# A change to a kernel

A Trainium2 kernel in Tile. Each change is traced through the code before it is run; then its result is given, and at the end why.

## The inputs

From the reference program:

~~~python
D_MODEL = 1024
BATCH = 1
SEQ = 512
DEPTH = 1
HEAD_DIM_A = 64
WIDTH_A = D_MODEL // 2
N_HEADS_A = WIDTH_A // HEAD_DIM_A
HEAD_DIM_B = 64
WIDTH_B = D_MODEL // 2
N_HEADS_B = WIDTH_B // HEAD_DIM_B
CONV_K = 5
CHUNK = 64
N_DIR = 2
N_GROUPS = 4
EXPERTS_PER_GROUP = 8
N_EXPERTS = N_GROUPS * EXPERTS_PER_GROUP
TOP_K = 2
D_EXPERT = D_MODEL // 4
N_MOD = 6
EPS = 1e-6
NEG_INF = -1e30
SPLIT_WIDTHS = (3 * WIDTH_A, WIDTH_A, 2 * N_DIR * N_HEADS_A,
                2 * WIDTH_B, WIDTH_B, WIDTH_B, 2 * N_DIR * N_HEADS_B, 2 * D_MODEL)
D_IN = sum(SPLIT_WIDTHS)
SPLIT_POINTS = tuple(sum(SPLIT_WIDTHS[: i + 1]) for i in range(len(SPLIT_WIDTHS) - 1))
kernel_name = "hybrid_gdn_mlstm_hiermoe_adaln"
~~~

The reference program's inputs, by name, type and shape:

~~~text
x: float32 [1, 512, 1024]
c: float32 [1, 1024]
ada_w: float32 [1, 1024, 6144]
ada_b: float32 [1, 6144]
norm_mix_g: float32 [1, 1024]
norm_ffn_g: float32 [1, 1024]
w_in: float32 [1, 1024, 6208]
gdn_conv_w: float32 [1, 5, 1536]
gdn_a_log: float32 [1, 2, 8]
gdn_dt_bias: float32 [1, 2, 8]
gdn_norm_g: float32 [1, 64]
mlstm_conv_w: float32 [1, 5, 1024]
mlstm_i_bias: float32 [1, 2, 8]
mlstm_f_bias: float32 [1, 2, 8]
mlstm_norm_g: float32 [1, 512]
w_branch_a: float32 [1, 512, 1024]
w_branch_b: float32 [1, 512, 1024]
w_out: float32 [1, 1024, 1024]
router_group: float32 [1, 1024, 4]
router_expert: float32 [1, 1024, 32]
w_gate: float32 [1, 32, 1024, 256]
w_up: float32 [1, 32, 1024, 256]
w_down: float32 [1, 32, 256, 1024]
final_norm_g: float32 [1024]
~~~

## The kernel

This version passes the check below. Parts that the changes do not touch are left out, as marked.

~~~python
from contextlib import ExitStack
from itertools import chain, islice
import concourse.bass as bass
import concourse.tile as tile
from concourse import mybir
F32 = mybir.dt.float32
F32R = mybir.dt.float32r
I32 = mybir.dt.int32
AF = mybir.ActivationFunctionType
OP = mybir.AluOpType
AX = mybir.AxisListType
PSUM = bass.MemoryType.PSUM
D, S, H, HD = 1024, 512, 8, 64
KD = D // 128
NT = S // 128
NCH = S // 64
NE, FE = 32, 256
EPS = 1e-6
NEG = -1e30
KEPT = ["ident", "blk64", "negf", "negb", "mskf", "mskb", "off32", "half32"]
GATE = ["anti", "tri64f", "tri64b", "tri128f", "tri128b", "sel0", "sel1", "last", "first"]
# ... lines 22 to 32 stand in the diff
    "bwh40": "v", "bwl00": "v", "bwl02": "v", "bwl03": "v", "bwl40": "v", "bwl41": "v", "ca0_0": "v", "ca0_3": "v",
    "ca1_0": "v", "ca1_2": "v", "ca1_3": "v", "cab0_1": "v", "cab0_3": "v", "cab1_0": "v", "cav2": "v", "cb3": "v",
    "cd0_0": "p", "cdb0_1": "p", "cdb0_3": "p", "cdv1": "p", "cdv2": "p", "cdv3": "p", "cxb0_3": "v", "cxb1_1": "v",
    "cxv1": "v", "cxv3": "v", "di01": "v", "di03": "a", "di12": "a", "di20": "a", "dn01": "g", "dn20": "g",
    "dn31": "g", "er00": "v", "er01": "v", "full0": "v", "full3": "g", "full4": "v", "full6": "v", "full7": "v",
# ... lines 38 to 59 left out
def make_consts():
# ... lines 61 to 64 left out
    m = {
# ... lines 66 to 75 left out
        "first": (i == 0) & (j >= 0),
# ... lines 77 to 83 left out
        "ones": np.ones((128, 128)),
        "slots": (j < 4) & (i // 32 == j) | (j == 4) * (i % 32) | (j == 5) * i,
    }
    return np.concatenate([np.asarray(m[k], np.float32) for k in CONSTS], axis=1)
def bcast_rows(ap_tensor, offset, n, parts=128):
    return bass.AP(tensor=ap_tensor, offset=offset, ap=[[0, parts], [1, n]])
# ... lines 90 to 94 left out
def _body(tc, nc, ctx, ins, out, consts_in):
    V, A, G, PE, DMA = nc.vector, nc.scalar, nc.gpsimd, nc.tensor, nc.sync
    x, w_in, ada_w = ins["x"][0], ins["w_in"][0], ins["ada_w"][0]
    pc = ctx.enter_context(tc.tile_pool(name="consts", bufs=1, side="left"))
# ... lines 99 to 101 left out
    psum = {"pool": stP.enter_context(tc.tile_pool(name="psum", bufs=1, space=PSUM)),
            "tags": {tag: (512, int(n)) for tag, n in zip(("acc", "m", "c"), eng("psum", "233", ["233", "242", "224", "323", "332"]))}}
    pdr = ctx.enter_context(tc.tile_pool(name="dram", bufs=1, space=bass.MemoryType.DRAM))
    uid = [0]
    def ps(tag, shape=None):
        uid[0] += 1
        n, b = psum["tags"][tag]
        return psum["pool"].tile([128, n], F32, name=f"ps_{tag}{uid[0]}", tag=tag, bufs=b)
    def dram(name, shape, dt=F32):
        return pdr.tile(shape, dt, name=name)
    ENGINE = {"v": V, "g": G}
    def nb(key, default, *choices):
        return eng("#" + key, default, (default,) + choices)
    def move(key, dst, src, scale=None, default="a", choices="av"):
        e = eng(key, default, choices)
        if e == "a":
            A.activation(dst, src, AF.Copy, **({} if scale is None else {"scale": scale}))
        elif scale is None:
            ENGINE[e].tensor_copy(dst, src)
        else:
            ENGINE[e].tensor_scalar(dst, src, scale, None, op0=OP.mult)
    def both(key, dst, a, b, op, default="v", choices="vg"):
        ENGINE[eng(key, default, choices)].tensor_tensor(dst, a, b, op=op)
    stS = ctx.enter_context(ExitStack())
    sm = stS.enter_context(tc.tile_pool(name="small", bufs=1, side="right"))
    rows = sm.tile([64, 128], F32, name="rows")
    DMA.dma_start(rows[56:64], ins["c"].rearrange("a (k p) -> (a k) p", p=128))
    DMA.dma_start(rows[0:48], ins["ada_b"].rearrange("a (k p) -> (a k) p", p=128))
    DMA.dma_start(rows[48:56], ins["norm_mix_g"].rearrange("a (k p) -> (a k) p", p=128))
    ident = pc.tile([128, 128], F32, name="ident")
    DMA.dma_start(ident, consts_in[:, 0:128])
    cst = sm.tile([128, len(KEPT) - 1, 128], F32, name="cst")
    C = {k: cst[:, i, :] for i, k in enumerate(KEPT[1:])}
    C["ident"] = ident
    def more_consts(pool, names):
        t = pool.tile([128, len(names), 128], F32, name="cst" + names[0])
        i0 = CONSTS.index(names[0])
        C.update({k: t[:, i, :] for i, k in enumerate(names)})
        return lambda: DMA.dma_start(t.rearrange("p a b -> p (a b)"), consts_in[:, i0 * 128:(i0 + len(names)) * 128])
    ones = pc.tile([128, 2], F32, name="ones2")
    V.memset(ones, 1.0)
    half = pc.tile([128, 16], F32, name="half")
    V.memset(half, -0.5)
    def rsqrt_small(dst, src, n):
        return G.tensor_tensor(dst, src, half[:src.shape[0], :n], op=OP.pow)
    cols = sm.tile([128, 64], F32, name="cols")
    pt = ps("m")
    PE.transpose(pt[:, :64], rows, C["ident"][:64, :64])
    V.tensor_copy(cols, pt[:, :64])
    cT = sm.tile([128, 8], F32, name="cT")
    th8 = sm.tile([128, 8], F32, name="th8")
# ... lines 153 to 158 stand in the diff
    hn_hi = ppr.tile([128, KD, S], F32R, name="hn_hi")
    hn_lo = ppr.tile([128, KD, S], F32R, name="hn_lo")
    cv = pr.enter_context(tc.tile_pool(name="conv", bufs=1, side="right"))
    stE = ctx.enter_context(ExitStack())
    load_gate_consts = more_consts(stE.enter_context(tc.tile_pool(name="gconst", bufs=1, side="right")), GATE)
    st1 = ctx.enter_context(ExitStack())
    s1 = st1.enter_context(tc.tile_pool(name="gtmp", bufs=1, side="right"))
# ... lines 166 to 168 left out
    p0 = st0.enter_context(tc.tile_pool(name="start", bufs=1, side="left"))
    xt = p0.tile([128, NT, D], F32, name="xt")
# ... lines 171 to 173 left out
    def load_w(src, n, name, first=False):
        raw = ppr.tile([128, KD, 128], F32, name=name + "_raw", tag="wraw", bufs=RAWP)
        for (s, o, m) in src:
            DMA.dma_start(raw[:, :, o:o + m], s.rearrange("(k p) n -> p k n", p=128))
        if not first:
            hi = ppr.tile([128, KD, 128], F32R, name=name + "_hi", tag="whi", bufs=nb("whi", 2, 3))
            lo = ppr.tile([128, KD, 128], F32R, name=name + "_lo", tag="wlo", bufs=nb("wlo", 2, 3))
        else:
            hi, lo = (pf.tile([128, KD, 128], F32R, name=f"{name}_{i}") for i in range(2))
        move("hi" + name, hi[:, :, :n], raw[:, :, :n], choices="avg")
        both("lo" + name, lo[:, :, :n], raw[:, :, :n], hi[:, :, :n].bitcast(F32), OP.subtract, "g")
# ... lines 185 to 193 left out
    adaw = {}
    def ada_load(q):
        adaw[q] = p0.tile([128, KD, 2, 256], F32, name=f"adaw{q}", tag="adaw", bufs=3)
        for b in range(2):
            c0 = b * D + q * 256
            DMA.dma_start(adaw[q][:, :, b], ada_w[:, c0:c0 + 256].rearrange("(k p) n -> p k n", p=128))
    times = {}
    def start(n):
        for ch in START[n]:
# ... lines 203 to 209 left out
    xnT = p0.tile([128, KD, S], F32, name="xnT")
    ss = p0.tile([128, NT], F32, name="ss")
    rst = p0.tile([128, NT], F32, name="rst")
    for t in range(NT):
        A.activation(xnT[:, 0:2].rearrange("p k s -> p (k s)"), xt[:, t], AF.Square, accum_out=ss[:, t:t + 1])
        V.tensor_scalar(ss[:, t:t + 1], ss[:, t:t + 1], 1.0 / D, EPS, op0=OP.mult, op1=OP.add)
        rsqrt_small(rst[:, t:t + 1], ss[:, t:t + 1], 1)
        move(f"xt{t}", xt[:, t], xt[:, t], rst[:, t:t + 1], choices="avg")
    for k in range(KD):
# ... lines 219 to 222 left out
    ab = sm.tile([128, 2, KD], F32, name="ab")
    ep = [ps(tag) for tag in [tag for tag in ("acc", "c", "m") for _ in range(psum["tags"][tag][1])][:5]]
    def early_part(i, q):
        (hi, lo), n = early[i]
        o = ep[i][:n]
        for k in (2 * q, 2 * q + 1):
            PE.matmul(o, hi[:, k, :n], hn_hi[:, k], start=(k == 0), stop=False)
            PE.matmul(o, hi[:, k, :n], hn_lo[:, k], start=False, stop=False)
            PE.matmul(o, lo[:, k, :n], hn_hi[:, k], start=False, stop=(k == KD - 1))
    in_order = ctx.enter_context(ExitStack())
# ... lines 233 to 248 stand in the diff
        V.scalar_tensor_tensor(ab[:, 1, k0:k0 + 2], ab[:, 1, k0:k0 + 2], 1.0,
                               cols[:, 48 + k0:50 + k0], op0=OP.add, op1=OP.mult)
        for k in (k0, k0 + 1):
            full = cv.tile([128, S], F32, name=f"full{k}", tag="cx", bufs=nb("cx", 2, 3))
            if eng(f"full{k}", "a", "avg") == "a":
                A.activation(full, xnT[:, k], AF.Identity, scale=ab[:, 1, k:k + 1], bias=ab[:, 0, k:k + 1])
# ... lines 255 to 258 left out
            both(f"hn{k}", hn_lo[:, k], full, hn_hi[:, k].bitcast(F32), OP.subtract, "v" if q == 3 else "g")
# ... lines 260 to 262 left out
    for nm, n in (("gdn_conv_w", 12), ("mlstm_conv_w", 8)):
        w = p0.tile([128, KD, 2, 256], F32, name="cwr" + nm, tag="adaw", bufs=3).rearrange("p k b n -> p (k b n)")
        DMA.dma_start(w[:5, 0:n * 128], ins[nm][0])
# ... lines 266 to 274 left out
    def proj_tile(c0):
# ... lines 276 to 279 left out
        p = ps("acc")
        for k in range(KD):
            PE.matmul(p, hi[:, k], hn_hi[:, k], start=(k == 0), stop=False)
            PE.matmul(p, hi[:, k], hn_lo[:, k], start=False, stop=False)
            PE.matmul(p, lo[:, k], hn_hi[:, k], start=False, stop=(k == KD - 1))
# ... lines 285 to 287 left out
    A.activation(gT, p[:64], AF.Copy)
# ... lines 289 to 294 left out
    for i, nm in enumerate(("gdn_dt_bias", "mlstm_f_bias", "mlstm_i_bias", "gdn_a_log")):
        a = ins[nm]
        DMA.dma_start(bias[:, i], bass.AP(tensor=a.tensor, offset=a.offset, ap=[[0, 128], [1, 16]]))
# ... lines 298 to 301 left out
    def bb(i, d):
        return bias[:, i, d * 8:d * 8 + 8].unsqueeze(1).to_broadcast([128, NT, H])
    for d in range(2):
# ... lines 305 to 307 left out
        A.activation(bet[:, d], gv[:, :, 0, d, 1], AF.Tanh, scale=0.5)
    V.tensor_scalar(zz[:, 1], zz[:, 1], -1.0, None, op0=OP.mult)
    V.tensor_scalar(bet, bet, 0.5, 0.5, op0=OP.mult, op1=OP.add)
# ... lines 311 to 313 left out
    A.activation(az, az, AF.Exp, scale=-1.0)
    ea = s1.tile([128, 16], F32, name="ea")
    A.activation(ea, bias[:, 3], AF.Exp)
    A.activation(az, az, AF.Ln, bias=1.0)
    V.scalar_tensor_tensor(zf, zf, 0.0, az, op0=OP.max, op1=OP.add)
    V.tensor_scalar(ea, ea, -1.0, None, op0=OP.mult)
    V.tensor_tensor(zz[:, 0], zz[:, 0], ea.rearrange("p (d h) -> p d h", d=2).unsqueeze(2).to_broadcast([128, 2, NT, H]),
# ... lines 321 to 327 left out
    for d, (t64, t128) in enumerate((("tri64f", "tri128f"), ("tri64b", "tri128b"))):
# ... lines 329 to 336 left out
    for c in range(2):
        p = ps("m")
        PE.matmul(p[:, :192], C[f"sel{c}"], y1.rearrange("p q d t h -> p (q d t h)"), start=True, stop=True)
        pv = p[:, :192].rearrange("p (qd t hp hh) -> p qd t hp hh", qd=6, t=NT, hp=4)
        for hh in range(2):
            pr_ = slice(hh * 64, hh * 64 + 64)
            dst = pk.rearrange("p q d hp (t c) -> p (q d) t hp c", c=2)
# ... lines 344 to 355 left out
    tmp = s1.tile([128, NT, 2, 16], F32, name="yrow")
# ... lines 357 to 383 left out
    def mlstm_scalars():
        st1 = ctx.enter_context(ExitStack())
        s1 = st1.enter_context(tc.tile_pool(name="mtmp", bufs=1, side="left"))
        apd = s1.tile([128, 2, NT, 40], F32, name="apd")
        G.memset(apd, 0.0)
        aa = sm.tile([128, 2, NT, H], F32, name="aa")
        V.tensor_tensor(aa, ii, yb, op=OP.subtract)
# ... lines 391 to 419 left out
        pv = p[:, :480].rearrange("p (k t c) -> p k t c", k=3, t=NT)
# ... lines 421 to 455 left out
        for _ in range(n):
# ... lines 457 to 463 left out
        A.activation(th, p, AF.Tanh, scale=0.5)
# ... lines 465 to 487 left out
        A.activation(th, ac, AF.Tanh, scale=0.5)
        sh = (lambda a: a.rearrange("p (n c) -> p n c", n=NCH)) if len(dst.shape) == 3 else (lambda a: a)
        V.scalar_tensor_tensor(dst, sh(th), 1.0, sh(ac), op0=OP.add, op1=OP.mult)
# ... lines 491 to 520 left out
    def gdn_pair(hp):
# ... lines 522 to 527 left out
        for j, col0 in ((0, 512), (1, 0)):
            p = proj_tile(col0 + hp * 128)
            nm = f"{j}_{hp}"
# ... lines 531 to 542 left out
        A.activation(nrm, nrm, AF.Exp, scale=-0.5)
# ... lines 544 to 575 left out
    def gdn_value(hp):
        p = proj_tile(1024 + hp * 128)
        nm = f"v{hp}"
# ... lines 579 to 584 left out
    for o in ORDER_A:
        if o == "x":
            mrow, aa, emt, ew, spb = mlstm_scalars()
# ... lines 588 to 592 left out
        for _ in g_:
# ... lines 594 to 642 left out
    pmd = stM.enter_context(tc.tile_pool(name="modw", bufs=1, side="right"))
# ... lines 644 to 649 left out
    def mod_chunk(q):
# ... lines 651 to 655 left out
        if way == "v":
            acc = pmd.tile([128, 256], F32, name=f"ac{q}", tag="ac", bufs=nb("ac", 1, 2))
# ... lines 658 to 671 left out
        if way != "v":
# ... lines 673 to 675 left out
            acc = wt[0][:, 0]
# ... lines 677 to 691 left out
    pb = stB.enter_context(tc.tile_pool(name="mlstm", bufs=1, side="right"))
# ... lines 693 to 695 left out
    def mlstm_pair(hp):
# ... lines 697 to 706 left out
        to = pb.tile([128, S], F32, name=f"to{hp}", tag="to", bufs=nb("to", 1, 2))
        A.activation(to, p, AF.Tanh, scale=0.5)
# ... lines 709 to 740 left out
        tot = pb.tile([128, 2, 2, NT, 65], F32, name=f"tot{hp}", tag="tot", bufs=nb("tot", 1, 2))
# ... lines 742 to 819 left out
        V.scalar_tensor_tensor(to, to, 1.0, p, op0=OP.add, op1=OP.mult)
# ... lines 821 to 829 left out
    def prep():
# ... lines 831 to 854 left out
        off = C["off32"][:, 0:64]
# ... lines 856 to 897 left out
    def scan():
        px_ = stC.enter_context(tc.tile_pool(name="scan", bufs=1, side="left"))
        z = None
        for s in range(NCH):
# ... lines 902 to 907 left out
            def rows(hh):
# ... lines 909 to 927 left out
            if s < NCH - 1:
                p = ps("c")
                pu = p.rearrange("p (d a j) -> p d a j", d=2, a=4)
# ... lines 931 to 983 left out
            p = ps("acc")
# ... lines 985 to 993 left out
    def first_branch():
        for hp in range(4):
# ... lines 996 to 1003 left out
            V.tensor_reduce(r, s2, axis=AX.X, op=OP.add)
            V.tensor_scalar(r, r, 1.0 / 64, EPS, op0=OP.mult, op1=OP.add)
            rsqrt_small(r, r, NCH)
            both(f"on{hp}", o, o, r.unsqueeze(2).to_broadcast([128, NCH, 64]), OP.mult)
            zv = zg.rearrange("p (n c) -> p n c", c=64)
            def gated(hh, n, m, res):
                z = zv[halves[hh], n:n + m]
                V.tensor_tensor(z, z, res, op=OP.mult)
            exchange(lambda n, both: oa[:, hp, n:min(n + 2, NCH)].rearrange("p n c -> p (n c)") if both
                     else oa[halves[1], hp, n], gated)
# ... lines 1014 to 1020 left out
    def operands():
        while stored and not unprojected[0]:
            i = stored.pop(0)
# ... lines 1024 to 1027 left out
    def second_branch():
        def merge(j, p):
# ... lines 1030 to 1033 left out
            both(f"yl{j}", yT[1][:, j], mg, yT[0][:, j].bitcast(F32), OP.subtract)
# ... lines 1035 to 1040 left out
    for c, n in (("p", 5), ("s", 8), ("g", 20), ("m", 28), ("d", 16)):
        for _ in range(n - ORDER_B.count(c) - ORDER_C.count(c) - (ORDER_A.count(c) if c == "g" else 0)):
# ... lines 1043 to 1046 left out
    hh = [pE.tile([128, 2, D], F32, name=f"h1{j}", tag="h1", bufs=2) for j in range(2)]
    h1 = [hh[t // 2][:, t % 2] for t in range(NT)]
    low = ctx.enter_context(tc.tile_pool(name="low", bufs=1, side="left"))
    LOW = {"la": 2}
    LOWQ = ("la", "la", "lb", "lc")
    stY = ctx.enter_context(ExitStack())
    pya = stY.enter_context(tc.tile_pool(name="yacc", bufs=1, side="left"))
    yacc = [h1[j // 2][:, j % 2 * S:j % 2 * S + S] for j in range(KD)]
# ... lines 1055 to 1060 left out
    for c in "mgfd":
        while take(todo[c], 1):
            pass
# ... lines 1064 to 1068 left out
    yT = [pY.tile([128, KD, S], F32R, name=f"yT{i}") for i in range(2)]
    modb = pY.tile([128, D], F32, name="modb")
    DMA.dma_start(modb, bass.AP(tensor=mdr.tensor, offset=mdr.offset + 2 * D, ap=[[0, 128], [1, D]]))
    pO = stY.enter_context(tc.tile_pool(name="outw", bufs=1, side="left"))
    def load_out():
        raws = []
        for q in range(4):
            raw = low.tile([128, 2, 512], F32, name=f"wor{q}", tag=LOWQ[q], bufs=LOW.get(LOWQ[q], 1))
            DMA.dma_start(raw, ins["w_out"][0][q * 256:q * 256 + 256, 0:512]
                          .rearrange("(k p) n -> p k n", p=128))
            raws.append(raw)
        return raws
    def out_weights(raws):
        w = []
        for q, raw in enumerate(raws):
# ... lines 1084 to 1086 left out
            both(f"wol{q}", lo, raw, hi.bitcast(F32), OP.subtract, "g")
            w.append((hi, lo))
        return w
    for _ in chain(operands(), second_branch()):
        pass
    wo = [out_weights(load_out())]
    for t in range(NT):
# ... lines 1094 to 1100 stand in the diff
    stW = ctx.enter_context(ExitStack())
    pw = stW.enter_context(tc.tile_pool(name="expw", bufs=1, side="right"))
    RAW = 9
    EXTRA = 4
    def weight_tile(nm):
        return pw.tile([128, 2048], F32, name="wr" + nm, tag="wraw", bufs=RAW)
    def load_part(r, e, c):
        if c == 2:
            DMA.dma_start(r.rearrange("p (e k n) -> p e k n", e=1, k=2), ins["w_down"][0, e].rearrange("e (k p) n -> p e k n", p=128))
        else:
            for b, nm in enumerate(("w_gate", "w_up")):
                DMA.dma_start(r[:, b * 1024:b * 1024 + 1024], ins[nm][0, e]
                              .rearrange("e (p k) n -> p (e k n)", p=128)[:, c * 1024:c * 1024 + 1024])
    WTS = {}
    h1d = dram("h1d", [S, D])
    order = []
# ... lines 1117 to 1122 stand in the diff
            return weight_tile(nm)
        pool, tag, n = ((pwx, "wx", EXTRA) if j < RAW + EXTRA else (pE, "h1", 2) if j < PLACES - 1 else (pw3, "w3", 1))
        return pool.tile([128, 2048], F32, name="wr" + nm, tag=tag, bufs=n)
    def load_ahead(limit):
        while len(WTS) < min(limit, len(order)):
# ... lines 1128 to 1134 stand in the diff
    G.iota(iot, pattern=[[1, 256]], base=0, channel_multiplier=0, allow_small_or_imprecise_dtypes=True)
    slots = kept([128, 8], "slots")
    zero = kept([128, 32], "zero")
    V.memset(zero, 0.0)
    acol = kept([128, 2, KD], "acol")
    DMA.dma_start(acol, mdr[0:2].rearrange("i (p k) -> p i k", p=128))
    ss = kept([128, NT], "ss2")
    e12 = kept([128, NT, 2, 4, 8], "e12")
# ... lines 1143 to 1148 stand in the diff
    pgr = kept([128, NT], "pgr")
    wv = kept([128, 2, NT], "wv")
    off = kept([128, NT + 1, 32], "off")
    V.memset(off[:, 0], 0.0)
    cslot, oslot = (kept([128, 32], nm) for nm in ("cslot", "oslot"))
# ... lines 1154 to 1157 left out
    rw = prl.tile([128, KD, 36], F32, name="rw")
# ... lines 1159 to 1172 left out
    mcol = prl.tile([128, 2, KD], F32, name="mcol")
    V.tensor_copy(mcol.rearrange("p i k -> p (i k)"), p[:, :16])
    rws = prl.tile([128, KD, 36], F32, name="rws")
    V.tensor_tensor(rws, rw, mcol[:, 1].unsqueeze(2).to_broadcast([128, KD, 36]), op=OP.mult)
    rwt = prl.tile([128, 36], F32, name="rwt")
    V.tensor_reduce(rwt, rws.rearrange("p k n -> p n k"), axis=AX.X, op=OP.add)
    V.tensor_tensor(rw, rw, mcol[:, 0].unsqueeze(2).to_broadcast([128, KD, 36]), op=OP.mult)
    p = ps("m")
    PE.matmul(p[:, :36], C["ones"], rwt, start=True, stop=True)
# ... lines 1182 to 1187 left out
    V.tensor_scalar(rev, iot[:, 0:32], -1.0, 64.0, op0=OP.mult, op1=OP.add)
    V.tensor_scalar(modb, modb, 0.5, None, op0=OP.mult)
    pcnt = ps("m")
    trir, onesr = (prt.tile([128, 128], F32R, name=nm) for nm in ("trir", "onesr"))
    A.activation(trir, C["tri128s1"], AF.Copy)
    A.activation(onesr, C["ones"], AF.Copy)
# ... lines 1194 to 1206 left out
    def norm_scale(t):
        sc = ss[:, t:t + 1]
        V.tensor_scalar(sc, s2[:, 1, t:t + 1], s2[:, 0, t:t + 1], 1.0 / D, op0=OP.add, op1=OP.mult)
        rsqrt_small(sc, sc, 1)
    def split_x(t, pool, tags, bufs):
        xv = h1[t].rearrange("q (p k) -> q k p", k=KD)
        hi, lo = (pool.tile([128, 1024], F32R, name=f"x{i}_{t}", tag=tags[i], bufs=bufs[i])
                  .rearrange("q (k p) -> q k p", k=KD) for i in range(2))
        if t < 2:
            full = prl.tile([128, 1024], F32, name=f"xf{t}").rearrange("q (k p) -> q k p", k=KD) if t == 0 else xf[0]
            xf.append(full)
            A.activation(full, xv, AF.Copy, scale=ss[:, t:t + 1])
            A.activation(hi, full, AF.Copy)
            G.tensor_tensor(lo, full, hi.bitcast(F32), op=OP.subtract)
        else:
            A.activation(hi, xv, AF.Copy, scale=ss[:, t:t + 1])
            yield
            V.scalar_tensor_tensor(lo, xv, ss[:, t:t + 1], hi.bitcast(F32), op0=OP.mult, op1=OP.subtract)
        xs[t] = hi, lo
        yield
    def choose(t):
        def small(shape, name, dt=F32):
            return prt.tile(shape, dt, name=f"{name}_{t}", tag=name, bufs=2)
# ... lines 1230 to 1235 left out
        gq, gi, q, at = small([128, 4], "gq"), small([128, 1], "gi"), small([128, 32], "q"), small([128, 1], "at")
        V.tensor_reduce(gmx[:, t:t + 1], gl, axis=AX.X, op=OP.max)
        yield
        V.scalar_tensor_tensor(gq, gl, gmx[:, t:t + 1], rev[:, 0:4], op0=OP.is_ge, op1=OP.mult)
        yield
        V.tensor_reduce(gi, gq, axis=AX.X, op=OP.max)
# ... lines 1242 to 1271 left out
        for _ in main:
# ... lines 1273 to 1275 left out
        for _ in others:
            pass
    def rank(t, es):
# ... lines 1279 to 1288 left out
        V.tensor_reduce(rowf, row, axis=AX.X, op=OP.add)
# ... lines 1290 to 1296 left out
    def project(c, t, part, p):
        ts = slice(t * 128, t * 128 + 128)
        for k in part:
# ... lines 1300 to 1302 left out
            PE.matmul(p, yT[1][:, k, ts], hi[:, k % 2], start=False, stop=(k == KD - 1))
    def residual(c, t, p, E, lead=0):
        for _ in range(lead):
            yield
        cs_ = slice(c * 512, c * 512 + 512)
# ... lines 1308 to 1314 left out
    in_order.enter_context(tc.manual_schedule(engines={mybir.EngineType.PE, mybir.EngineType.Activation,
                                                       mybir.EngineType.DVE, mybir.EngineType.Pool}))
    hT, es, ohs, xs, parts, xf = {}, {}, {}, {}, {}, []
    def out_split(q):
# ... lines 1319 to 1321 left out
        both(f"ol{q}", lo, raw, hi.bitcast(F32), OP.subtract, "g" if q == 1 else "v")
        wo[1].append((hi, lo))
    wo.append([])
    for i in range(2 * NT):
        (c, t), (c1, t1) = divmod(i, NT), divmod(i - 1, NT)
        p = ps("acc")
# ... lines 1328 to 1335 left out
        if c and t >= 2:
            rank(t - 2, es[t - 2])
# ... lines 1338 to 1341 left out
        if c1 == 0 and i >= 1:
            V.tensor_scalar(s2[:, 0, t1:t1 + 1], s2[:, 0, t1:t1 + 1], D * EPS, None, op0=OP.add)
            V.tensor_copy(lg[:, t1], pl[:, t1 * 36:t1 * 36 + 36])
        res = residual(c, t, p, ENGINE[eng(f"res{c}{t}", "v" if t == NT - 1 else "g", "vg")])
        if c and t >= 1:
            others = [res]
            if t >= 2:
                cx = columns(t - 2), split_x(t - 2, low, ("la", ("lb", "lc")[t - 2]), (2, 1))
                others += cx
            if t == NT - 1:
                last2 = choose(t - 1)
                for _ in range(3):
                    next(last2)
# ... lines 1355 to 1363 left out
    xall = pm.tile([128, KD, 2 * S + SEG], F32, name="xall")
    banks = [0]
    def bank(t, k2):
        p = ps(("c", "c", "acc", "c", "acc")[banks[0] % 5])
# ... lines 1368 to 1372 left out
    def dispatch(t, engines, ready=(), part=range(4)):
        for k2, engine in zip(part, engines):
            p = ready[k2] if k2 in ready else bank(t, k2)
            for k in range(2):
# ... lines 1377 to 1380 left out
                else:
                    A.activation(xo, po, AF.Identity, scale=acol[:, 0, kk:kk + 1], bias=acol[:, 1, kk:kk + 1])
                yield
    pwx = stX.enter_context(tc.tile_pool(name="expw2", bufs=1, side="left"))
    load_ahead(RAW + EXTRA)
    ready = {}
    pwd = None
    def route_dispatch():
        for t in range(NT):
# ... lines 1390 to 1396 stand in the diff
            yield
    def route_columns():
        for t in range(2, NT):
            yield from columns(t)
    def route_ranks():
        for t in range(2, NT):
            rank(t, es[t])
            yield
    def route_counts():
        pv = pcnt[:, 0:384].rearrange("p (t e) -> p t e", t=NT)
        V.tensor_copy(cnt, pv[:, :, 32:64])
        yield
        V.scalar_tensor_tensor(base, cnt, -1.0, pv[:, :, 64:96], op0=OP.mult, op1=OP.add)
        yield
# ... lines 1411 to 1416 stand in the diff
        V.tensor_tensor(ge, lg[:, :, 0:4], gmx.unsqueeze(2).to_broadcast([128, NT, 4]), op=OP.subtract)
        yield
    def route_zero():
        G.memset(xall[:, :, 2 * S:], 0.0)
        yield
    def route_scale():
        norm_scale(NT - 1)
        yield
    def route_logits_in():
        nonlocal pwd
        hT[1, NT - 1] = logits_in(NT - 1, 1)
        stT.close()
        pwd = stX.enter_context(tc.tile_pool(name="expd", bufs=1, side="left"))
        yield
# ... lines 1431 to 1437 stand in the diff
        next(steps[ch], None)
    run(*steps.values())
    stR.close()
    stP.close()
    psum["pool"] = ctx.enter_context(tc.tile_pool(name="psum2", bufs=1, space=PSUM))
# ... lines 1443 to 1445 left out
    px = stX.enter_context(tc.tile_pool(name="expx", bufs=1, side="left"))
    gt2 = px.tile([128, 768], F32, name="gt2")
    for i, (n, w) in enumerate(((64, 512), (64, 512), (32, 256), (32, 256), (32, 256), (32, 256))):
        r, c, o = ((i, 0, i * 512) if i < 2 else (i - 2, 512, (i - 2) * 256))
        DMA.dma_start(gt2[r * n:r * n + n, c:c + w], bass.AP(tensor=mdr.tensor, offset=mdr.offset + 3 * D + o, ap=[[0, n], [1, w]]))
    ybuf = dram("ybuf", [2 * S, D])
# ... lines 1452 to 1458 stand in the diff
        vs = nc.values_load_multi_w_load_instructions(
            cols, engines=[mybir.EngineType.Activation], min_val=0, max_val=2 * S,
            skip_runtime_bounds_check_because=skip)[1]
        for t in range(NT):
            o = slice(t * SEG, t * SEG + SEG)
            if len(vs) > NT:
# ... lines 1465 to 1472 stand in the diff
                if n == 64:
                    for b in range(2):
                        PE.matmul(p[64 * b:64 * b + 64, 0:256], xg[:, kk, 0:64], r[:, b], **f)
# ... lines 1476 to 1511 stand in the diff
                                    in_=y, in_offset=None, bounds_check=parts * 2 * S - 1, oob_is_err=False).ins
    def t32(nm, n=32):
        return px.tile([128, n], F32, name=nm)
    jcol, pcol = slots[:, 4:5], slots[:, 5:6]
# ... lines 1516 to 1532 stand in the diff
            for j in range(2, parts):
# ... lines 1534 to 1543 stand in the diff
            V.tensor_tensor(big, src, slots[:, 0:NT].unsqueeze(2).to_broadcast([128, NT, 32]), op=OP.mult)
            yield
            V.tensor_reduce(dst, big.rearrange("p t e -> p e t"), axis=AX.X, op=OP.add)
            yield
        V.tensor_tensor(big, local, base, op=OP.subtract)
        yield
        V.tensor_tensor(big, big, off[:, 0:NT], op=OP.add)
        yield
        V.tensor_tensor(big, big, first.unsqueeze(1).to_broadcast([128, NT, 32]), op=OP.add)
# ... lines 1553 to 1557 left out
        rowf = tmp[:, 0:NT * 2]
        V.tensor_reduce(rowf, e2.rearrange("p t i e -> p (t i) e"), axis=AX.X, op=OP.add)
# ... lines 1560 to 1564 left out
        V.tensor_reduce(pgr, ge, axis=AX.X, op=OP.add)
        yield
        V.tensor_tensor(e21, m12[:, :, 1], m12[:, :, 0], op=OP.subtract)
# ... lines 1568 to 1578 left out
        V.tensor_tensor(wv[:, 1], wv[:, 0], e21, op=OP.mult)
        yield
        V.tensor_reduce(most, cnt.rearrange("p t e -> p e t"), axis=AX.X, op=OP.max)
        yield
        V.tensor_scalar(bstart, most, float(SEG), None, op0=OP.is_gt)
# ... lines 1584 to 1589 stand in the diff
            V.scalar_tensor_tensor(bend, most, float(SEG * b), bend, op0=OP.is_gt, op1=OP.add)
            yield
        V.tensor_tensor(bstart, bstart, bend, op=OP.mult)
        yield
        V.tensor_tensor_scan(bend, bstart, zero, 0.0, op0=OP.add, op1=OP.add)
        yield
        V.tensor_tensor(bstart, bend, bstart, op=OP.subtract)
        yield
# ... lines 1598 to 1614 stand in the diff
        if 0 <= l < NE - 2:
# ... lines 1616 to 1637 stand in the diff
    DMA.dma_start(fg, bass.AP(tensor=ins["final_norm_g"].tensor, offset=ins["final_norm_g"].offset, ap=[[0, 128], [1, D]]))
    rr = [pw.tile([128, 2048], F32, name=f"rr{t}", tag="wraw", bufs=RAW).rearrange("p (i d) -> p i d", i=2) for t in range(NT)]
    hb = [pw.tile([128, 2048], F32, name=f"hb{j}", tag="wraw", bufs=RAW).rearrange("p (t d) -> p t d", t=2) for j in range(2)]
    for j in range(2):
        DMA.dma_start(hb[j], h1d[j * 256:j * 256 + 256].rearrange("(t p) d -> p t d", p=128))
    nblk = nc.values_load(nvi[0:1, 0:1], min_val=0, max_val=NV, skip_runtime_bounds_check_because=skip)
    with tc.For_i(0, nblk, 1) as i:
        num = t32("num", 1)
        V.tensor_copy(num, iot[:, bass.ds(i, 1)])
        one = most
        V.tensor_scalar(one, bend, num, None, op0=OP.is_le)
        ef = t32("ef", 1)
        V.tensor_reduce(ef, one, axis=AX.X, op=OP.add)
        ei = px.tile([128, 1], I32, name="ei")
        V.tensor_scalar(ei, ef, float(NE - 1), None, op0=OP.min)
        V.tensor_scalar(one, iot[:, 0:32], ef, None, op0=OP.is_equal)
        def of_expert(nm, table):
            v = t32(nm, 1)
            V.tensor_tensor(tmp, one, table, op=OP.mult)
            V.tensor_reduce(v, tmp, axis=AX.X, op=OP.add)
            return v
        b0 = of_expert("b0", bstart)
        V.tensor_tensor(b0, num, b0, op=OP.subtract)
        V.tensor_scalar(b0, b0, float(SEG), None, op0=OP.mult)
        jj = t32("jj", 1)
        V.tensor_tensor(jj, jcol, b0, op=OP.add)
        V.tensor_tensor(big, base, one.unsqueeze(1).to_broadcast([128, NT, 32]), op=OP.mult)
        c0 = t32("c0", NT)
        V.tensor_reduce(c0, big, axis=AX.X, op=OP.add)
        V.scalar_tensor_tensor(c0, iot[:, 0:NT], 256.0, c0, op0=OP.mult, op1=OP.add)
        ci = px.tile([128, NT], I32, name="ci")
        V.tensor_scalar(ci, c0, b0, 2.0 * S, op0=OP.add, op1=OP.min)
        ix = px.tile([128, 1], I32, name="ixv")
        far = of_expert("far", cslot)
        V.tensor_scalar(far, far, jj, 4096.0, op0=OP.is_le, op1=OP.mult)
        for nm, table in (("r0", oslot), ("r1", first)):
            V.tensor_tensor(far, far, of_expert(nm, table), op=OP.add)
        V.tensor_tensor(ix, far, jj, op=OP.add)
        ev = nc.values_load(ei[0:1, 0:1], engines=[mybir.EngineType.SP], min_val=0, max_val=NE - 1,
                            skip_runtime_bounds_check_because=skip)
        raw = [weight_tile(f"v_{c}") for c in range(3)]
        for c in range(3):
            load_part(raw[c], bass.ds(ev, 1), c)
        gtv = pwx.tile([128, 2048], F32, name="gtv", tag="wx", bufs=EXTRA)[:, 0:D]
        DMA.dma_start(gtv, bass.AP(tensor=mdr.tensor, offset=mdr.offset + 3 * D, ap=[[0, 128], [1, D]]))
        x_in = low.tile([128, KD, NT * SEG], F32, name="xgv", tag="lc", bufs=1)
        expert_in(ci[0:1], x_in)
        pu = ps("m")
        for kk in range(KD):
            r = raw[kk // 4].rearrange("p (b k n) -> p b k n", b=2, k=4)[:, :, kk % 4]
            PE.matmul(pu.rearrange("q (b n) -> q b n", b=2), x_in[:, kk], r, start=(kk == 0), stop=(kk == KD - 1))
        act = low.tile([128, KD, NT * SEG], F32, name="actv", tag="lb", bufs=1).rearrange("p k n -> p (k n)")[:, 0:FE]
        A.activation(act, pu[:, 0:FE], AF.Tanh, scale=0.5)
        V.scalar_tensor_tensor(act, act, 1.0, pu[:, 0:FE], op0=OP.add, op1=OP.mult)
        V.tensor_tensor(act, act, pu[:, FE:2 * FE], op=OP.mult)
# ... lines 1693 to 1695 left out
        atv = pwd.tile([128, KD, XW], F32, name="atv", tag="dh", bufs=1).rearrange("p k n -> p (k n)")[:, 0:256]
        A.activation(atv, p[:, 0:256], AF.Copy)
        p = ps("d")
        for j in range(2):
            for c in range(2):
                PE.matmul(p[:, c * 512:(c + 1) * 512], atv[:, j * 128:j * 128 + 128],
                          raw[2][:, j * D + c * 512:j * D + (c + 1) * 512], start=(j == 0), stop=(j == 1))
        y = low.tile([128, D], F32, name="yv", tag="la", bufs=2)
        V.tensor_tensor(y, p, gtv, op=OP.mult)
        write(y, ix)
    for t in range(NT):
        for i in range(2):
            G.indirect_dma_start(out=rr[t][:, i], out_offset=None, in_=ybuf,
                                 in_offset=bass.IndirectOffsetOnAxis(ap=rowi[:, t, i:i + 1], axis=0))
    s4 = t32("s4", 2)
    hv = [hb[t // 2][:, t % 2] for t in range(NT)]
    ctx.enter_context(tc.manual_schedule(engines={mybir.EngineType.Activation, mybir.EngineType.DVE,
                                                  mybir.EngineType.Pool}))
    def add(t, i, c=slice(0, D)):
        V.scalar_tensor_tensor(hv[t][:, c], rr[t][:, i, c], wv[:, i, t:t + 1], hv[t][:, c], op0=OP.mult, op1=OP.add)
    def scale(t):
        sc = ss[:, t:t + 1]
        V.tensor_scalar(sc, sc, 1.0 / D, EPS, op0=OP.mult, op1=OP.add)
        rsqrt_small(sc, sc, 1)
    def store(t, ap, c=slice(0, D)):
        DMA.dma_start(out[0, t * 128:(t + 1) * 128, c], ap)
    last = NT - 1
    for t in range(last):
        add(t, 0)
        if t:
            scale(t - 1)
            A.activation(rr[t - 1][:, 0], hv[t - 1], AF.Copy, scale=ss[:, t - 1:t])
# ... lines 1728 to 1774 left out
~~~

## The check

Each version is built for the chip and then run in the instruction-level simulator with its race detector on. The run must end, and the outputs must be finite and agree with the reference within bounds. A version can fail by a data race, a semaphore race, a deadlock, NaN or inf, wrong values, a read of memory that it has not written, or a refusal by the build. The simulator fills memory that was never written with NaN and refuses most reads of bytes that still belong to an earlier tile. Tile gives a tile its slot at its first write; tiles of one tag take their slots in the order in which the code first writes them, while other ready work may be reordered; a deadlock over slots is found when the kernel is built. The race detector takes semaphore waits and drains, with what follows from them, as order. Queue order serves between TensorE's matmuls and transposes, except in the row-tile case below; on another engine it does not order a compute instruction's write after an earlier compute instruction's read, whatever the distance. It also counts as data races, when nothing orders them, two engines on one PSUM bank and 32-partition quadrant, reads included; two matmuls from different row tiles of one tiling mode into one bank and quadrant; and two Pool instructions in which different Q7 cores both read or both write the same 16 partitions, the cores being counted from each operand's start partition. A wait on an engine's compute instruction covers its earlier compute instructions. Most reads of SBUF or PSUM bytes last written under another tensor's name are refused, padding included.

## Change 1, to the kernel above

~~~diff
--- before.py
+++ after.py
@@ -22,11 +22,11 @@
 ROUTE = ["tri128s1", "ones", "slots"]
 CONSTS = KEPT + GATE + ROUTE
 NCONST = 128 * len(CONSTS)
-START = "a|awwwqaq2011aq200q210|w|123w433|4|344".split("|")
+START = "aa|awwqaqwq01201201q20|w|123w433|4|344".split("|")
 ORDER_A = "00001011x111222434530375236323672"
 ORDER_B = "dggggggggggggmggmppppdmddmpmmgmsdgsmdmmgdsmdmmsddmdsmdmsmddgsmdmgmmdmsmgm"
 ORDER_C = "ffmffbmmffbbfbmf"
-ROUTE_ORDER = "cBccccckLckDckBcDcscccSkcDDDOcCSCDDDrCSDXKDCKDCCCCKDCCCCDKCCYCDCCCDrDXKYDKDKZDGKTDDTDDDTTDDDDDDDD"
+ROUTE_ORDER = "cBccccckLXckDckBcDcsccckcDDDOXcCCDDDrCDKDCYKDCCCCKDCCCCDKCCCDCCCDrDYKDKDKZDKTTTDTGDTDTDTDTDDDDDD"
 GORDER = list(range(4,20))+list(range(4))
 CHOICE = {
     "#cb": 2, "#dn": 3, "#ib": 2, "#iq": 3, "#kq": 3, "#mb": 2, "#mu": 3, "#rn": 3, "bh5": "v", "bh6": "v",
@@ -153,6 +153,13 @@
     A.activation(th8, cols[:, 56:64], AF.Tanh, scale=0.5)
     V.scalar_tensor_tensor(cT, th8, 1.0, cols[:, 56:64], op0=OP.add, op1=OP.mult)
     V.tensor_scalar(cT, cT, 0.5, None, op0=OP.mult)
+    quarter = pc.tile([128, 1], F32, name="quarter")
+    V.memset(quarter, 0.0)
+    for j in range(4):
+        V.memset(quarter[32 * j:32 * j + 1], 1.0)
+    def condition(p, w, k0, n):
+        for j in range(4):
+            PE.matmul(p[32 * j:32 * j + 32, 0:n], cT[:, k0 + j:k0 + j + 1].to_broadcast([128, 32]), w(k0 + j), start=(k0 == 0), stop=(k0 + 4 == KD))
     gg = sm.tile([128, 4, NCH, 64], F32, name="gg")
     pr = ctx.enter_context(ExitStack())
     ppr = pr.enter_context(tc.tile_pool(name="proj", bufs=1, side="right"))
@@ -233,16 +240,15 @@
     in_order.enter_context(tc.manual_schedule(engines={mybir.EngineType.PE}))
     def modulation(q):
         p = ps("m")
+        for k0 in (0, 4):
+            condition(p, lambda k: adaw[q][:, k].rearrange("p b n -> p (b n)"), k0, 512)
         acc = p0.tile([128, 2, 256], F32, name=f"adac{q}", tag="adac", bufs=2)
-        for k in range(KD):
-            if k == 0:
-                V.tensor_scalar(acc, adaw[q][:, k], cT[:, k:k + 1], None, op0=OP.mult)
-            else:
-                V.scalar_tensor_tensor(acc, adaw[q][:, k], cT[:, k:k + 1], acc, op0=OP.mult, op1=OP.add)
+        A.activation(acc.rearrange("p b n -> p (b n)"), p, AF.Copy)
+        p = ps("m")
         for b in range(2):
             for j in range(2):
                 PE.matmul(p[:, b * 2 + j:b * 2 + j + 1], acc[:, b, j * 128:(j + 1) * 128],
-                          ones[:, 0:1], start=True, stop=True)
+                          quarter, start=True, stop=True)
         k0 = 2 * q
         V.tensor_tensor(ab[:, :, k0:k0 + 2], p[:, 0:4].rearrange("p (b j) -> p b j", b=2),
                         cols[:, 0:16].rearrange("p (b k) -> p b k", b=2)[:, :, k0:k0 + 2], op=OP.add)
@@ -1094,7 +1100,8 @@
         DMA.dma_start(h1[t], x[t * 128:t * 128 + 128])
     pr.close()
     stS.close()
-    CAP = 96
+    CAP, NARROW = 96, 64
+    FIXED, WIDE = 8, 9
     SEG = 32
     NV = 2 * (2 * S // SEG)
     pk = ctx.enter_context(tc.tile_pool(name="routed", bufs=1, side="right"))
@@ -1117,6 +1124,7 @@
     for e in range(NE + 1):
         order += ([(e, 0), (e, 1)] if e < NE else []) + [(e - 1, 2)] * (e > 0)
     PLACES = RAW + EXTRA + 3
+    which = {}
     def slot(nm, i):
         j = i % PLACES
         if j < RAW:
@@ -1128,7 +1136,10 @@
             i = len(WTS)
             e, c = order[i]
             WTS[e, c] = slot(f"{e}_{c}", i)
-            load_part(WTS[e, c], slice(e, e + 1), c)
+            if e >= FIXED and e not in which:
+                which[e] = nc.values_load(eid[0:1, e:e + 1], engines=[mybir.EngineType.SP], min_val=0, max_val=NE - 1,
+                                          skip_runtime_bounds_check_because="a permutation of the experts")
+            load_part(WTS[e, c], slice(e, e + 1) if e < FIXED else bass.ds(which[e], 1), c)
     def kept(shape, name, dt=F32):
         return pk.tile(shape, dt, name=name)
     iot = kept([128, 256], "iot")
@@ -1143,6 +1154,9 @@
     cnt = kept([128, NT, 32], "cnt")
     base = kept([128, NT, 32], "base")
     local = kept([128, NT, 32], "local")
+    eid = kept([128, 32], "eid", I32)
+    colsp = kept([128, 32, 2 * NT], "colsp", I32)
+    G.memset(colsp[0:1], 0)
     cols = kept([128, 32, 2 * NT], "cols", I32)
     ge, e21 = kept([128, NT, 4], "ge"), kept([128, NT], "e21")
     m12 = kept([128, NT, 2], "m12")
@@ -1390,7 +1404,7 @@
             yield from dispatch(t, [eng(f"di{t}{k2}", dflt, "av") for k2, dflt in enumerate(("aaav", "aava", "vava", "vava")[t])],
                                 ready if t == 0 else ())
     def route_input(t):
-        yield from split_x(t, *((low, ("la", "lb"), (2, 1)) if t < NT - 1 else (pwd, ("dh", "dl"), (1, 1))))
+        yield from split_x(t, *((low, ("la", "lb"), (2, 1)) if t == NT - 1 else (pwd, ("dh", "dl"), (1, 1))))
     def route_banks():
         for k2 in (0, 1):
             ready[k2] = bank(0, k2)
@@ -1411,6 +1425,11 @@
         V.scalar_tensor_tensor(cols.rearrange("p e t -> p t e")[:, 0:NT], iot[:, 0:NT].unsqueeze(2).to_broadcast([128, NT, 32]), 256.0,
                                base, op0=OP.mult, op1=OP.add)
         yield
+        for t in range(NT):
+            V.tensor_tensor(off[:, t + 1], off[:, t], cnt[:, t], op=OP.add)
+            yield
+        V.tensor_scalar(cols.rearrange("p e t -> p t e")[:, NT:], off[:, 0:NT], float(CAP), None, op0=OP.min)
+        yield
         V.tensor_copy(local, pv[:, :, 0:32])
         yield
     def route_groups():
@@ -1431,7 +1450,7 @@
     def route_logits_out():
         logits_out(NT - 1, 1, hT[1, NT - 1])
         yield
-    steps = {"S": iter(()), "B": route_banks(), "L": route_logits_in(), "O": route_logits_out(), "s": route_scale(),
+    steps = {"B": route_banks(), "L": route_logits_in(), "O": route_logits_out(), "s": route_scale(),
              "c": last2, "k": cx[0], "D": route_dispatch(), "X": route_input(NT - 2), "Y": route_input(NT - 1), "r": route_ranks(), "C": choose(NT - 1),
              "K": route_columns(), "T": route_counts(), "G": route_groups(), "Z": route_zero()}
     for ch in ROUTE_ORDER:
@@ -1452,7 +1471,7 @@
     skip = "the tables are built on the chip from counts that add up to 2*S"
     XW = CAP + SEG
     xin = [pool.tile([128, KD, XW], F32, name=f"xin{i}", tag=tag, bufs=1)
-           for i, (pool, tag) in enumerate(((low, "lc"), (low, "lb"), (pwd, "dh"), (pwd, "dl")))]
+           for i, (pool, tag) in enumerate(((low, "lc"), (pwd, "dh"), (pwd, "dl"), (low, "lb")))]
     for x_ in xin:
         G.memset(x_, 0.0)
     def expert_in(cols, xg):
@@ -1465,8 +1484,8 @@
                 o = bass.ds(nc.s_assert_within(vs[NT + t], 0, CAP, skip_runtime_bounds_check_because="the table is bounded by CAP")
                             if t else 0, SEG)
             A.activation(xg[:, :, o], xall[:, :, bass.ds(vs[t], SEG)], AF.Copy)
-    def up(p, xg, w):
-        for n in (64, 32):
+    def up(p, xg, w, wide):
+        for n in (64, 32)[:1 + wide]:
             for kk in range(KD):
                 r = w[kk // 4].rearrange("p (b k n) -> p b k n", b=2, k=4)[:, :, kk % 4]
                 f = dict(start=(kk == 0), stop=(kk == KD - 1))
@@ -1476,36 +1495,40 @@
                 else:
                     for g in range(4):
                         PE.matmul(p[32 * g:32 * g + 32, 256:384], xg[:, kk, 64:96], r[:, g // 2, g % 2 * 128:g % 2 * 128 + 128], **f)
-    def activate(p, nm):
-        act = px.tile([64, 384], F32, name="act" + nm, tag="act", bufs=2)
-        A.activation(act, p[0:64, 0:384], AF.Tanh, scale=0.5)
-        V.scalar_tensor_tensor(act, act, 1.0, p[0:64, 0:384], op0=OP.add, op1=OP.mult)
-        V.tensor_tensor(act, act, p[64:128, 0:384], op=OP.mult)
+    def activate(p, nm, wide):
+        n = 384 if wide else 256
+        act = px.tile([64, 384], F32, name="act" + nm, tag="act", bufs=1)[:, 0:n]
+        A.activation(act, p[0:64, 0:n], AF.Tanh, scale=0.5)
+        V.scalar_tensor_tensor(act, act, 1.0, p[0:64, 0:n], op0=OP.add, op1=OP.mult)
+        V.tensor_tensor(act, act, p[64:128, 0:n], op=OP.mult)
         return act
-    def turn(act, nm):
+    def turn(act, nm, wide):
         p = ps("m")
-        pv = p[:, 0:2 * CAP].rearrange("p (j c) -> p j c", j=2)
+        n = CAP if wide else NARROW
+        pv = p[:, 0:2 * n].rearrange("p (j c) -> p j c", j=2)
         i64 = C["ident"][0:64, 0:64]
         for j in range(2):
             PE.matmul(pv[:, j, 0:64], act[:, j * 128:j * 128 + 128], i64, start=True, stop=True)
-        PE.matmul(pv[:, :, 64:96], act[:, 256:384], i64, start=True, stop=True)
-        at = px.tile([128, 2, CAP], F32, name="at" + nm, tag="at", bufs=2)
+        if wide:
+            PE.matmul(pv[:, :, 64:96], act[:, 256:384], i64, start=True, stop=True)
+        at = px.tile([128, 2, CAP], F32, name="at" + nm, tag="at", bufs=2)[:, :, 0:n]
         A.activation(at, pv, AF.Copy)
         return at
-    def down(at, w):
+    def down(at, w, wide):
         p = ps("d")
         for j in range(2):
             for c in range(2):
                 PE.matmul(p[64 * c:64 * c + 64, 0:512], at[:, j, 0:64], w[:, j * D + c * 512:j * D + c * 512 + 512],
                           start=(j == 0), stop=(j == 1))
-        for j in range(2):
+        for j in range(2 if wide else 0):
             for c in range(4):
                 PE.matmul(p[32 * c:32 * c + 32, 512:768], at[:, j, 64:96], w[:, j * D + c * 256:j * D + c * 256 + 256],
                           start=(j == 0), stop=(j == 1))
         return p
-    def gated(p, nm):
-        y = low.tile([128, D], F32, name="y" + nm, tag="la", bufs=2)[:, 0:768]
-        V.tensor_tensor(y, p[:, 0:768], gt2, op=OP.mult)
+    def gated(p, nm, wide):
+        n = 768 if wide else 512
+        y = low.tile([128, D], F32, name="y" + nm, tag="la", bufs=2)[:, 0:n]
+        V.tensor_tensor(y, p[:, 0:n], gt2[:, 0:n], op=OP.mult)
         return y
     def write(y, ix, parts=1):
         return G.indirect_dma_start(out=ybuf.rearrange("r (a n) -> (r a) n", a=parts), out_offset=bass.IndirectOffsetOnAxis(ap=ix, axis=0),
@@ -1516,17 +1539,11 @@
     tot = off[:, NT]
     big = px.tile([128, NT, 32], F32, name="big")
     first = t32("first")
-    idx = px.tile([128, 2, 32], I32, name="idx")
+    idx, idxp = (px.tile([128, 2, 32], I32, name=nm) for nm in ("idx", "idxp"))
     bend, bstart = t32("bend"), t32("bstart")
     nvi = px.tile([128, 1], I32, name="nvi")
     tmp, most, num2 = t32("tmp"), t32("most"), t32("num2", 2)
-    def tables():
-        for t in range(NT):
-            V.tensor_tensor(off[:, t + 1], off[:, t], cnt[:, t], op=OP.add)
-        V.tensor_scalar(cols.rearrange("p e t -> p t e")[:, NT:], off[:, 0:NT], float(CAP), None, op0=OP.min)
-    def tables2():
-        V.tensor_tensor_scan(first, tot, zero, 0.0, op0=OP.add, op1=OP.add)
-        V.tensor_tensor(first, first, tot, op=OP.subtract)
+    def rows_of(idx, tot, first, s=slice(0, NE)):
         for i, (n, s0) in enumerate(((64, 0), (32, 64))):
             parts = 128 // n
             V.tensor_scalar(num2[:, 0:1], pcol, float(n), None, op0=OP.is_ge)
@@ -1534,10 +1551,43 @@
                 V.scalar_tensor_tensor(num2[:, 0:1], pcol, float(n * j), num2[:, 0:1], op0=OP.is_ge, op1=OP.add)
             V.scalar_tensor_tensor(num2[:, 1:2], num2[:, 0:1], -float(n), pcol, op0=OP.mult, op1=OP.add)
             V.tensor_scalar(num2[:, 1:2], num2[:, 1:2], float(s0), None, op0=OP.add)
-            V.tensor_scalar(tmp, tot, num2[:, 1:2], 16384.0, op0=OP.is_le, op1=OP.mult)
-            V.tensor_tensor(tmp, tmp, first, op=OP.add)
-            V.tensor_scalar(tmp, tmp, num2[:, 1:2], float(parts), op0=OP.add, op1=OP.mult)
-            V.tensor_scalar(idx[:, i], tmp, num2[:, 0:1], None, op0=OP.add)
+            V.tensor_scalar(tmp[:, s], tot[:, s], num2[:, 1:2], 16384.0, op0=OP.is_le, op1=OP.mult)
+            V.tensor_tensor(tmp[:, s], tmp[:, s], first[:, s], op=OP.add)
+            V.tensor_scalar(tmp[:, s], tmp[:, s], num2[:, 1:2], float(parts), op0=OP.add, op1=OP.mult)
+            V.tensor_scalar(idx[:, i, s], tmp[:, s], num2[:, 0:1], None, op0=OP.add)
+            yield
+    rank, over, perm, prod = t32("rank"), t32("over"), t32("perm", 32 * (NE - FIXED)), t32("prod", 32 * (NE - FIXED))
+    totp, firstp = t32("totp"), t32("firstp")
+    perm, prod = (x_.rearrange("p (s e) -> p s e", e=32) for x_ in (perm, prod))
+    def order_of_steps():
+        V.tensor_scalar(over, iot[:, 0:32], float(FIXED), None, op0=OP.is_lt)
+        V.scalar_tensor_tensor(over, tot, float(NARROW), over, op0=OP.is_gt, op1=OP.max)
+        V.tensor_tensor_scan(bstart, over, zero, 0.0, op0=OP.add, op1=OP.add)
+        V.scalar_tensor_tensor(tmp, iot[:, 0:32], bstart[:, 31:32], bstart, op0=OP.add, op1=OP.subtract)
+        V.scalar_tensor_tensor(rank, bstart, -1.0, tmp, op0=OP.add, op1=OP.subtract)
+        V.tensor_tensor(rank, rank, over, op=OP.mult)
+        V.tensor_tensor(rank, rank, tmp, op=OP.add)
+        V.tensor_tensor(perm, rank.unsqueeze(1).to_broadcast([128, NE - FIXED, 32]),
+                        iot[:, FIXED:32].unsqueeze(2).to_broadcast([128, NE - FIXED, 32]), op=OP.is_equal)
+        yield from permuted(tmp, iot[:, 0:32], slice(0, 1))
+        V.tensor_copy(eid[0:1, FIXED:], tmp[0:1, FIXED:])
+    def permuted(dst, table, rows=slice(0, 128)):
+        V.tensor_tensor(prod[rows], perm[rows], table[rows].unsqueeze(1).to_broadcast([rows.stop, NE - FIXED, 32]), op=OP.mult)
+        yield
+        V.tensor_reduce(dst[rows, FIXED:], prod[rows], axis=AX.X, op=OP.add)
+        yield
+    def tables():
+        one = slice(0, 1)
+        for t in range(NT):
+            yield from permuted(tmp, base[:, t], one)
+            V.tensor_scalar(colsp[one, FIXED:, t], tmp[one, FIXED:], 256.0 * t, None, op0=OP.add)
+            if t:
+                yield from permuted(tmp, off[:, t], one)
+                V.tensor_scalar(colsp[one, FIXED:, NT + t], tmp[one, FIXED:], float(CAP), None, op0=OP.min)
+        yield from permuted(totp, tot)
+        yield from permuted(firstp, first)
+        yield from rows_of(idxp, totp, firstp, slice(FIXED, NE))
+        yield from late_tables()
     rowi = kept([128, NT, 2], "rowi", I32)
     def late_tables():
         for dst, src in ((cslot, cnt), (oslot, off[:, 0:NT])):
@@ -1584,6 +1634,12 @@
         yield
         V.scalar_tensor_tensor(bstart, tot, 50.0, bstart, op0=OP.is_gt, op1=OP.max)
         yield
+        V.tensor_scalar(rank, rank, float(WIDE), None, op0=OP.is_ge)
+        yield
+        V.scalar_tensor_tensor(rank, tot, float(NARROW), rank, op0=OP.is_gt, op1=OP.mult)
+        yield
+        V.tensor_tensor(bstart, bstart, rank, op=OP.max)
+        yield
         V.tensor_scalar(bend, most, float(SEG), 1.0, op0=OP.is_gt, op1=OP.add)
         yield
         for b in range(2, 128 // SEG):
@@ -1598,17 +1654,22 @@
         V.tensor_copy(nvi, bend[:, 31:32])
         yield
     at, py, wrote = {}, {}, []
-    tables()
     for i in range(2):
-        expert_in(cols[0:1, i], xin[i % 4])
-    tables2()
+        expert_in(cols[0:1, i], xin[i])
+    for _ in order_of_steps():
+        pass
+    V.tensor_tensor_scan(first, tot, zero, 0.0, op0=OP.add, op1=OP.add)
+    V.tensor_tensor(first, first, tot, op=OP.subtract)
+    for _ in rows_of(idx, tot, first):
+        pass
     def finish(l):
-        y = gated(py.pop(l), f"{l}")
-        for i, c in enumerate((slice(0, 512), slice(512, 768))):
-            wrote.append(write(y[:, c], idx[:, i, l:l + 1], 2 + 2 * i))
+        wide = l < WIDE
+        y = gated(py.pop(l), f"{l}", wide)
+        for i, c in enumerate((slice(0, 512), slice(512, 768))[:1 + wide]):
+            wrote.append(write(y[:, c], (idx if l < FIXED else idxp)[:, i, l:l + 1], 2 + 2 * i))
             if len(wrote) > 1:
                 tc.declare_no_dep(wrote[-1], wrote[-2], reason="the experts' rows are disjoint, and so are an expert's slots")
-    late = late_tables()
+    late = tables()
     done = 0
     for e in range(NE + 1):
         b, l = e - 1, e - 2
@@ -1616,22 +1677,24 @@
             finish(l)
         if e < NE:
             pu = ps("m")
-            up(pu, xin[e % 4], [WTS[e, c] for c in range(2)])
+            up(pu, xin[e % 4], [WTS[e, c] for c in range(2)], e < WIDE)
             done += 2
             load_ahead(PLACES + done)
-            act = activate(pu, f"{e}")
+            act = activate(pu, f"{e}", e < WIDE)
             if e + 2 < NE:
-                expert_in(cols[0:1, e + 2], xin[(e + 2) % 4])
-            for _ in range(3 if e > 4 else 0):
+                expert_in((cols if e + 2 < FIXED else colsp)[0:1, e + 2], xin[(e + 2) % 4])
+            for _ in range(3):
                 next(late, None)
         if b >= 0:
-            py[b] = down(at[b], WTS[b, 2])
+            py[b] = down(at[b], WTS[b, 2], b < WIDE)
             done += 1
             load_ahead(PLACES + done)
             if b >= NE - 2:
                 finish(b)
         if e < NE:
-            at[e] = turn(act, f"{e}")
+            at[e] = turn(act, f"{e}", e < WIDE)
+            for _ in range(0 if e > 8 else 2):
+                next(late, None)
     run(late)
     in_order.close()
     fg = pw.tile([128, 2048], F32, name="fg", tag="wraw", bufs=RAW)[:, 0:D]
~~~

### Trace

1. Hunks in order.
- START and ROUTE_ORDER: new load and routing orders; X and Y each occur twice, and S is dropped.
- `quarter` [128,1] in pc and `condition`: matmuls into 32-partition slices of an "m" PSUM bank.
- `modulation`: the VectorE sum becomes `condition`, a ScalarE copy and a matmul with `quarter`, with two ps("m") per call.
- Constants NARROW 64, FIXED 8, WIDE 9.
- `which` and `load_ahead`: for e ≥ 8 the weights are loaded through a register read from `eid`.
- `eid` and `colsp` are new; row 0 of `colsp` is memset.
- `route_input`: t=2 goes to pwd dh/dl, t=3 to low la/lb.
- `route_counts` takes over the `off` sums and the upper half of `cols`.
- `xin` tags are reordered.
- `up`, `activate`, `turn`, `down` and `gated` gain `wide`; act bufs goes from 2 to 1.
- `idxp`, `rows_of`, `order_of_steps`, `permuted` and a new `tables` are added: rank, over, perm, prod, totp, firstp.
- `late_tables` flags steps at or past WIDE with tot > 64.
- Main loop: new call order, `idxp` and `colsp` for steps ≥ 8.

2. `condition`. For k0=0, column tile j gets cT[:, j] broadcast times chunk j with start=True. For k0=4 it adds chunk 4+j with stop=True. The Trainium skill's page "PSUM — Partial Sum Buffer" states that groups in different quadrants of one bank are independent, so the four starts do not clear one another. All 128 partitions by 512 columns are written before the copy into `acc`. `quarter` selects partitions 0, 32, 64 and 96, which sums the four partials over all 8 chunks, equal to the old sum. The memsets start at multiples of 32. The lhsT has step 0 in its free dimension; the Trainium skill does not say whether that is refused, so it stays an open risk. The "m" tag has 3 slots by default; the use of `ep` is partly left out.

3. `route_input`. The new order begins "cBccccckLX": L at index 8 creates `pwd`, and X follows at index 9, so the pool is not None when the generator body first runs. `split_x` with t ≥ 2 yields twice, and each of X and Y occurs twice, so `xs[t]` is set on the second letter. `cx` is last assigned at t=3 as `columns(1), split_x(1, low, ("la","lc"))`, so la holds x0_0 and x0_1 in its two slots, lb holds x1_0 and lc holds x1_1. Y then needs an la slot and lb, freed once tile 0 is dispatched. The first Y stands at "DDDrCDKDCY", after the D letters counted thus: one in "ckD", one in "BcD", three in "cDDDO", three in "CCDDDr", two more, ten in all. `dispatch` yields 4×2 = 8 times per tile, so tile 0 is written out before Y. With the manual order this leaves no slot cycle in the printed lines.

4. `route_counts`. Visible yields: cnt, base, cols, four sums, the min and local, 9 in all. The tail "TTTDTGDTDTDTDT" holds 8 T, and `run(*steps.values())` takes the rest. `off[:, 0]` is memset earlier, and `cnt` is written by the first T. The reads follow their writes.

5. Is `eid` written before it is read? It is written only in `order_of_steps`: `V.tensor_copy(eid[0:1, FIXED:], tmp[0:1, FIXED:])`. The order list is (0,0),(0,1), then per e: (e,0),(e,1),(e-1,2). So (e,0) sits at index 3e−1, and (8,0) at 23. `load_ahead(RAW + EXTRA)` loads indices 0 to 12, up to (4,1). PLACES is 16. In the loop, e=0 gives done=2 and limit 18; e=1 gives 4 then 5, limit 21; e=2 gives 7, limit 23, which loads up to index 22; then done=8 gives limit 24 and loads index 23. That is well after `order_of_steps` has run, and the read is of `eid[0:1, 8:9]`, inside the written part.

6. Permutation. over[e] = 1 for e < 8 or tot > 64. `bstart` is its inclusive scan, taken with the same operands as the existing scans. tmp = e + total − scan, which for a non-over expert is total plus the count of earlier non-over experts. rank = (scan − 1 − tmp)·over + tmp, so over experts get scan − 1. Experts 0 to 7 keep ranks 0 to 7. Example with no heavy expert: total 8, e=8 gives 8+8−8 = 8 and e=31 gives 31. It is a permutation. `perm[s,e]` compares rank[e] with s+8. `order_of_steps` yields only inside `permuted`, and it is drained in full.

7. Timing of `tables`. `colsp` needs yields: t=0 takes 2, t=1..3 take 4 each, so 14 yields. The last `colsp` write happens on next number 15. Each trip e ≤ 8 makes 3+2 = 5 nexts, so number 15 falls at the end of e=2. The first read, `colsp[0:1, 8]`, is at e=6. Column NT+0 comes from the memset. Then totp (15, 16), firstp (17, 18) and `rows_of` (19, 20) finish by the end of e=3. `idxp` is first read in `finish(8)` near e=10. `permuted(totp, tot)` writes only columns 8 and up, and `rows_of` reads the slice `slice(FIXED, NE)`. Every reader comes after its writer.

8. Shared scratch. During the main loop `tmp` is held across yields only inside the one generator `late`; the main loop itself does not touch it. `bstart` is overwritten in `late_tables` by the `is_gt` on `most`. `rank` is overwritten after `perm` was formed from it. `prod[0:1]` is written and read on the same rows.

9. Narrow steps. From step 9 on only slots 0 to 63 are computed. `up` writes pu[:, 0:256] in two 64-partition tiles, and `activate` reads 0:256. `turn` writes and reads pv of 2×64 columns, `down` writes 0:512, and `gated` reads 0:512. Experts at step ≥ 9 have tot ≤ 64 unless flagged. The new lines add `rank ≥ 9 and tot > 64` to `bstart`, which already holds `tot > 50` by the unchanged line, so the dynamic loop recomputes those experts with expert-indexed tables. `WTS[e, c]`, `colsp` and `idxp` all use the step index through the same `perm`; `rowi` and `first` remain expert-based and agree with `firstp`.

10. `xin` and `act`. The tags lc, dh, dl and lb are released after the dispatch of tiles 1, 2, 2 and 3. lb is last; the memset before the loop takes its slot for xin[3], and `expert_in` first copies into xin[3] at e=1. With act bufs=1, act e+1 waits for `turn(e)`, which is written at the end of trip e, before `activate(e+1)`. Both fit the manual order.

11. Space and registers. `perm` and `prod` add 3072 bytes each, `colsp` 1024, smaller tables about 900; act gives back 1536. The net is near 6.5 KiB, and the total cannot be formed from the printed lines. Each `which[e]` serves three loads up to (e,2), so only about two registers are live at once.

12. Weighing. No certain fault was found. The open risks are SBUF space, the broadcast lhsT, and slot order in lines left out, all of which would show at the build. The riskiest new access is the `values_load` of `eid`; it is closed by `for _ in order_of_steps(): pass` standing before the loop whose third trip first reaches index 23. The forecast is that the version passes.

Verdict before the run: it passes the check (chance of passing: 66 in 100).

### Result

The version passed the check.

## Why change 1 passed

A near version read memory that it had not written, or went out of bounds:

~~~text
RuntimeError: Attempt to read data for sbuf tensor colsp_5140 (id: 566) accessed memory that's potentially conflicting with
  - egw_583 (line 375, 
~~~

From that version to this one:

~~~diff
--- before.py
+++ after.py
@@ -1157,4 +1157,5 @@
     eid = kept([128, 32], "eid", I32)
     colsp = kept([128, 32, 2 * NT], "colsp", I32)
+    G.memset(colsp[0:1], 0)
     cols = kept([128, 32, 2 * NT], "cols", I32)
     ge, e21 = kept([128, NT, 4], "ge"), kept([128, NT], "e21")
~~~

The weakest place is the new table `colsp`. For steps from `FIXED` on, `expert_in` receives `colsp[0:1, e + 2]`, all `2 * NT` = 8 columns, and `values_load_multi_w_load_instructions` loads every one. `tables` writes columns 0 to 3 for each `t`, but writes `colsp[one, FIXED:, NT + t]` only under `if t:`, that is columns 5 to 7. Column 4 has no writer there. Its value is discarded (`if t else 0`), yet its bytes are read. `G.memset(colsp[0:1], 0)` writes the whole row under the tile's own name first.

The near version lacks that line. Its message names `colsp_5140` in conflict with `egw_583`, an earlier tile on those bytes; the reader is likely the load at `e = 6`, the first use of `colsp`. The rule comes from the check and the message: most reads of bytes last written under another tensor's name are refused, this register load's included, whether the value is used or not. The old kernel made the same load on `cols`, where one `tensor_scalar` over `[:, NT:]` wrote all four upper columns.

The other seven columns are written by the 15th `next(late, None)`, at the end of `e = 2`. `eid` is written before load index 23 reads it. The chip was not run, with or without the memset.

The trace in hindsight. The forecast was right. Step 7 decided it: "Column NT+0 comes from the memset", with the writes ending at `e = 2` and the first read at `e = 6`. Step 12 named the `eid` load as riskiest; the near version shows that `colsp` was the access that broke. The result settles the three open doubts for the build and simulator: SBUF space, the broadcast lhsT in `condition`, and slot order. Step 2 rested on left-out uses of `ep`, step 3 on left-out parts of `dispatch`, step 4 on the unprinted `run`, step 9 on left-out parts of `late_tables`; step 11 formed no space total.

To carry over. When a change adds a second table that an existing register load reads a whole row at a time, list the columns each writer covers, conditional writers such as `if t:` included. A column whose value is discarded still needs a write under that tile's name before the load.
